# A change to a kernel

A Trainium2 kernel in raw Bass. Each change is traced through the code before it is run; then its result is given, and at the end why.

## The inputs

From the reference program:

~~~python
D_MODEL = 1024
BATCH = 1
SEQ = 128
DEPTH = 1
DEC_BATCH = 1
DEC_SEQ = 512
PAST_LEN = 128
GRID_W = 64
D_MIX = D_MODEL
N_HEADS_A = 8
HEAD_DIM_A = 64
D_ATT = N_HEADS_A * HEAD_DIM_A
WIN_R = 8
WIN_C = 16
Q_BLOCK = 128
D_RNN = D_MODEL // 4
RG_BLOCKS = 4
RG_BLK = D_RNN // RG_BLOCKS
RG_CONV = 4
RG_C = 8.0
D_HY = D_MODEL // 4
HY_ORDER = 2
HY_CONV = 3
POS_EMB_DIM = 33
FILTER_HIDDEN = 64
N_GROUPS = 4
EXPERTS_PER_GROUP = 4
N_EXPERTS = N_GROUPS * EXPERTS_PER_GROUP
D_EXPERT = 256
TOP_K = 2
D_IN = 3 * D_ATT + 2 * D_RNN + 3 * D_HY
ALPHA = (2.0 * DEPTH) ** 0.25
OUT_SCALE = (8.0 * DEPTH) ** -0.25
LN_EPS = 1e-5
F32 = jnp.float32
kernel_name = 'hybrid_natten_rglru_hyena_hmoe_step'
~~~

## The kernel

This version passes the check below. Parts that the changes do not touch are left out, as marked.

~~~python
import math
from contextlib import ExitStack
import numpy as np
import concourse.bass as bass
from concourse import mybir
P = 128
D = 1024
KT = D // P
NCTX, NLAT = 128, 512
NTOK = NCTX + NLAT
TT = NTOK // P
H, HD = 8, 64
GRID, ROWS = 64, 8
WIN_R, WIN_C = 8, 16
NHY = 256
NE, NG, EPG, FE = 16, 4, 4, 256
MIN_TILES = 2 * NTOK // P
MAX_TILES = 26
ALPHA = 2.0 ** 0.25
LN_EPS = 1e-5
HIDDEN = 64
FEATS = 33
WPC = 256
RING = 3
NMOD1 = 16
NMOD2 = 32
BIG = 1e30
DCPAD = 63
HALF = NTOK // 2
HROWS = (HALF - NCTX) // GRID
LATW = [256, 384, 384, 256]
KEY0 = [0, 0, 1, 2]
COLOFF = [0, -16, -16, -16]
_COLS = {}
def _layout():
    at = 0
    for name, n in (("b_mod", NMOD1), ("rg_cw", 8), ("rg_cb", 2), ("ba", 4), ("bx", 4), ("lam", 4), ("h0", 4),
                    ("hy_cw", 18), ("hy_cb", 6), ("hy_b1", 1), ("hy_b2", 1), ("freq", 2),
                    ("negt", 5), ("not0", 1), ("dc_lat", 1), ("ds_lat", 1), ("dc_ctx", 1), ("ds_ctx", 1),
                    ("iota4", 4), ("iota26", 26), ("even13", 13)):
        _COLS[name] = (at, n)
        at += n
    return at
NPAR = _layout()
def build(nc, t):
    F = mybir.dt.float32
    I32 = mybir.dt.int32
    ALU = mybir.AluOpType
    ACT = mybir.ActivationFunctionType
    AX = mybir.AxisListType
    V, S, G, T = nc.vector, nc.scalar, nc.gpsimd, nc.tensor
    ctx = ExitStack()
    with ctx:
        def sem(name):
            return ctx.enter_context(nc.semaphore(name))
        ARENA = 52900
        def split_view(name, at, *dims):
            with nc.sbuf_tensor(name + "_before", [P, at], F), \
                    nc.sbuf_tensor(name, [P, dims[0] * dims[1]], mybir.dt.float32r) as a:
                return a[:, :].rearrange("p (a b) -> p a b", a=dims[0])
        SM = 1504
        MTAT = SM + RING * KT * WPC
        UTLAT = MTAT + KT * NTOK + TT * D + 11264 + 4 * NTOK
        UTH = [split_view(f"u_high{k}", MTAT + k * NTOK, 1, NTOK)[:, 0, :] for k in range(KT)]
        UTL = [split_view(f"u_low{k}", UTLAT + k * NTOK, 1, NTOK)[:, 0, :] for k in range(KT)]
        WL = [split_view(f"w_low{q}", SM + q * KT * WPC, KT, WPC) for q in range(2)]
        WH = [split_view(f"w_high{q}", SM + 2 * KT * WPC + q * KT * P, KT, P) for q in range(2)]
        arena = ctx.enter_context(nc.sbuf_tensor("arena", [P, ARENA], F))
        eids = ctx.enter_context(nc.sbuf_tensor("expert_of_tile", [P, MAX_TILES], I32))
        npair = ctx.enter_context(nc.sbuf_tensor("tile_pairs", [P, 1], I32))
        slots = ctx.enter_context(nc.sbuf_tensor("slots", [P, 2 * TT], I32))
        tokid = ctx.enter_context(nc.sbuf_tensor("token_ids", [P, TT], I32))
        zeroid = ctx.enter_context(nc.sbuf_tensor("zero_ids", [P, MAX_TILES], I32))
        toks = ctx.enter_context(nc.sbuf_tensor("token_of_slot", [P, MAX_TILES], I32))
        tokc = ctx.enter_context(nc.sbuf_tensor("token_of_slot_now", [P, 2], I32))
        B = [ctx.enter_context(nc.psum_tensor(f"bank{i}", [P, 512], F)) for i in range(8)]
        class Region:
            def __init__(self, start, size):
                self.at, self.end = start, start + size
            def take(self, *dims):
                n = 1
                for d in dims:
                    n *= d
                a = arena[:, self.at:self.at + n]
                self.at += n
                assert self.at <= self.end, (self.at, self.end)
                if len(dims) == 2:
                    a = a.rearrange("p (a b) -> p a b", a=dims[0])
                elif len(dims) == 3:
                    a = a.rearrange("p (a b c) -> p a b c", a=dims[0], b=dims[1])
                return a
        base = Region(0, 1700)
        ident = base.take(P)
        upper = base.take(P)
        ones = base.take(P)
        params = base.take(NPAR)
        cond = base.take(KT, 2)
# ... lines 98 to 100 left out
        modc = base.take(2 * NMOD1)
# ... lines 102 to 115 left out
        MT = Region(MTAT, KT * NTOK).take(KT, NTOK)
        LATE = MTAT + KT * NTOK
        xr_ = Region(LATE, TT * D)
        X = xr_.take(TT, D)
        xr2 = Region(LATE, TT * D)
        HYT = xr2.take(TT, 3 * NHY)
        GATE = xr2.take(2, NTOK)
        h1 = Region(xr_.end, 11264)
        HC = h1.take(4, 512)
        HS = h1.take(4, 512)
        HDm = h1.take(512)
        HCc = h1.take(512)
        HSc = h1.take(512)
        HDc = h1.take(512)
        RT = h1.take(4, 2, NTOK)
        RTC = RT.rearrange("p a b c -> p (a b c)")
        UTF = RTC.rearrange("p (k n) -> p k n", k=KT)
        mrow1 = RTC[0:2, 0:P * NMOD1]
        mrow2 = RTC[0:2, 0:P * NMOD2]
        h2 = Region(xr_.end, 11264)
        BM = [h2.take(4, 384) for _ in range(2)]
        masks = h2.take(256 + 384 + 256)
        TS = [h2.take(512) for _ in range(2)]
        PR = [h2.take(512) for _ in range(2)]
        PTs = [h2.take(512) for _ in range(2)]
        OS = [h2.take(512) for _ in range(2)]
        assert h2.at + D <= h1.end
        ZERO = arena[:, h1.end - D:h1.end]
        f1 = Region(h1.end, 11532)
        EV = f1.take(TT, 512)
        OD = f1.take(TT, 512)
        WN = f1.take(D)
        HF = f1.take(NTOK)
        FA = f1.take(NTOK)
        FB = f1.take(NTOK)
# ... lines 151 to 155 left out
        NXR = NTOK + 6
        f2 = Region(h1.end, 11532)
        VC = arena[:, f2.at:f2.at + 4 * NTOK].rearrange("p (a b) -> p a b", a=4)
        assert UTLAT == f2.at + 4 * NTOK
        ZA = f2.take(TT, NHY)
        ZB = f2.take(TT, NHY)
        YA = f2.take(TT, NHY)
        YB = f2.take(TT, NHY)
        VT = f2.take(TT, 512)
        KTt = f2.take(4, NTOK)
        XRP = f2.take(2, NXR)
        NK = XRP.rearrange("p a b -> p (a b)")[:, 0:512]
        q_ = Region(f1.end, 20000)
        NHP = NTOK + 4
        qh = Region(q_.at, 4 * NHP)
        HYP = [qh.take(NHP) for _ in range(2)]
        HYC = [qh.take(NHP) for _ in range(2)]
        QT = q_.take(4, NTOK)
        q_.at = qh.end
        cKT = q_.take(4, P)
        cV = q_.take(512)
        XC = q_.take(2, NXR - 3)
# ... lines 178 to 202 left out
        LO = late.take(TT, 20)
# ... lines 204 to 206 left out
        MH, SL, SX = (late.take(TT, NE) for _ in range(3))
        TC, TI = (late.take(NE) for _ in range(2))
        EI = late.take(MAX_TILES, NE)
        EJ = late.take(MAX_TILES)
# ... lines 211 to 226 left out
        def ycols(ft):
            return YA[:, ft, :], YB[:, ft, :], ZA[:, ft, :], ZB[:, ft, :]
        def skz(i):
            return ZA[:, i, :]
        def col(name, i=0, rows=P):
            a = _COLS[name][0] + i
            return params[0:rows, a:a + 1]
# ... lines 234 to 239 left out
        piece_used = sem("piece_used")
# ... lines 241 to 291 left out
        m1_ev = sem("m1_ev")
        m1_mm = sem("m1_mm")
        mb_in = sem("mb_in")
        mr_ev = sem("mr_ev")
        mr_st = sem("mr_st")
# ... lines 297 to 372 left out
        mod_scr, u2_scr, tok_scr, y_scr = t["mod_scr"], t["u2_scr"], t["tok_scr"], t["y_scr"]
        hy0, xr0, gate0, q0, k0, v0 = 2048, 1536, 1792, 0, 512, 1024
        pieces = [("w_mod", WPC * i) for i in range(8)]
        pieces += [("w_in", hy0), ("w_in", hy0 + 256), ("w_in", hy0 + 512), ("w_in", xr0), ("w_in", gate0),
                   ("w_in", q0), ("w_in", q0 + 256), ("w_in", k0), ("w_in", k0 + 256),
                   ("w_in", v0), ("w_in", v0 + 256)]
        pieces += [("w_mod", 2048 + WPC * i) for i in range(16)]
        def wait_used(eng, p):
            if p < 8:
                eng.wait_ge(piece_used, p + 1)
            elif p < 19:
                eng.wait_ge(proj_mm, 2 * (p - 8) + 2)
            else:
                eng.wait_ge(piece_used, 8 + p - 18)
        slot_of = [n % 2 if 8 <= n < 19 else n % RING for n in range(len(pieces))]
        def wait_piece(eng, n):
            eng.wait_ge(ring_in[slot_of[n]], 16 * slot_of[:n + 1].count(slot_of[n]))
        def mod2_bank(p):
            return B[p % 3][0:2, 0:WPC]
        block = ctx.enter_context(nc.Block())
        @block.sync
        def _(eng):
            eng.wait_ge(ld_filt, 16 * 5)
            for n, (name, c0) in enumerate(pieces):
                former = [q for q in range(n) if slot_of[q] == slot_of[n]]
                if n == 20:
                    wait_used(eng, 18)
                elif former:
                    wait_used(eng, former[-1])
                eng.dma_start(ring[slot_of[n]][:, :, :],
                              t[name].rearrange("(k p) n -> p k n", p=P)[:, :, c0:c0 + WPC]
                              ).then_inc(ring_in[slot_of[n]], 16)
                if 3 <= n < 3 + TT:
                    i = n - 3
                    eng.dma_start(X[:, i, :], t["x"][i * P:(i + 1) * P, :]).then_inc(ld_x[i], 16)
            eng.wait_ge(hyo_mm, 2)
            eng.wait_ge(rg_fin, 1)
            for p in range(4):
                eng.dma_start(wo[p], t["w_out"].rearrange("(k p) n -> p k n", p=P)[:, :, p * WPC:(p + 1) * WPC]
                              ).then_inc(wo_in, 16)
            eng.wait_ge(yz_rdy, 1)
            for k in range(MIN_TILES, MAX_TILES):
                eng.dma_start(y_scr[k * P:(k + 1) * P, :], ZERO).then_inc(yz_st, 16)
            eng.wait_ge(ot_ev, 5)
            eng.wait_ge(hyo_ev, 4)
            eng.wait_ge(k_st, 48)
            eng.wait_ge(yz_st, 16 * (MAX_TILES - MIN_TILES))
            for i in range(TT):
                eng.dma_start(X1[:, i, :], t["x"][i * P:(i + 1) * P, :]).then_inc(ld_x[i], 16)
            eng.wait_ge(mix_mm, 2 * TT)
            eng.wait_ge(slots_rdy, 2)
            np_ = eng.value_load(npair[0:1, 0:1], min_val=1, max_val=MAX_TILES // 2)
            with eng.Fori(0, np_) as i:
                for j in range(2):
                    e = eng.value_load(eids[0:1, bass.ds(i * 2 + j, 1)], min_val=0, max_val=NE - 1)
                    row = eng.snap(e * D)
                    rowd = eng.snap(e * FE)
                    free = eng.snap(i * 2 + j + 1)
                    eng.wait_ge(gu_mm, free)
                    eng.dma_start(wgu[j][:, :, 0:FE],
                                  t["moe_w_gate"][bass.ds(row, D), :].rearrange("(k p) n -> p k n", p=P)
                                  ).then_inc(wgu_in[j], 16)
                    eng.dma_start(wgu[j][:, :, FE:2 * FE],
                                  t["moe_w_up"][bass.ds(row, D), :].rearrange("(k p) n -> p k n", p=P)
                                  ).then_inc(wgu_in[j], 16)
                    eng.wait_ge(tok_in, 16)
                    eng.wait_ge(dn_mm, free)
                    eng.dma_start(wdn[j][:, :, :],
                                  t["moe_w_down"][bass.ds(rowd, FE), :].rearrange("(k p) n -> p k n", p=P)
                                  ).then_inc(wdn_in[j], 16)
            for i in range(TT):
                if i < TT - 1:
                    eng.wait_ge(fin_rdy, i + 1)
                else:
                    eng.wait_ge(fin_last, 1)
                eng.dma_start(t["y"][i * P:(i + 1) * P, :], X1[:, i, :]).then_inc(out_st, 16)
            eng.wait_ge(out_st, 16 * TT)
# ... lines 450 to 452 left out
            def after(s, v=1):
                count[s] = count.get(s, 0) + v
                eng.wait_ge(s, count[s])
            def step(ins):
                ins.then_inc(po, 1)
                after(po)
# ... lines 459 to 469 left out
            def low_half(m):
                eng.wait_ge(wh_rdy, m + 1)
                w = slice((m % 2) * P, (m % 2 + 1) * P)
                s_ = slot_of[8 + m // 2]
                G.tensor_tensor(WL[s_][:, :, w], ring[s_][:, :, w], WH[m % 2].bitcast(F), ALU.subtract
                                ).then_inc(wl_rdy, 1)
# ... lines 476 to 572 left out
        def _(eng):
            count = {}
            def after(s, v=1):
                count[s] = count.get(s, 0) + v
                eng.wait_ge(s, count[s])
            def step(ins):
                ins.then_inc(ac, 1)
                after(ac)
            for dst, name in ((ident, "ident"), (upper, "upper"), (ones, "ones"), (params, "params"),
                              (cond, "cond"), (wrt, "wrt")):
                eng.dma_start(dst, t[name]).then_inc(ld_small, 16)
            eng.dma_start(brt, t["brt"].partition_broadcast(P)).then_inc(ld_small, 16)
            eng.dma_start(tokid[:, :], t["tokid"]).then_inc(ld_small, 16)
            eng.dma_start(feats[0:FEATS, :], t["feats"]).then_inc(ld_filt, 16)
            eng.dma_start(w1[0:FEATS, :], t["hy_w1"]).then_inc(ld_filt, 16)
            eng.dma_start(w2[0:HIDDEN, :], t["hy_w2"]).then_inc(ld_filt, 16)
            eng.dma_start(w3[0:HIDDEN, :], t["hy_w3"]).then_inc(ld_filt, 16)
            eng.dma_start(decay, t["decay"].partition_broadcast(P)).then_inc(ld_filt, 16)
            eng.wait_ge(ld_small, 16 * 8)
            S.activation(sig, cond, ACT.Tanh, scale=0.5).then_inc(cond_rdy, 1)
            after(cond_rdy)
            eng.wait_ge(sp_in, 1)
            S.activation(sp[:, 1, :], sp[:, 1, :], ACT.Exp, scale=-1.0).then_inc(sp_exp, 1)
            after(sp_exp)
            for layer in range(2):
                eng.wait_ge(filt_arg, layer + 1)
                S.activation(HF[0:HIDDEN, :], FA[0:HIDDEN, :], ACT.Sin).then_inc(filt_sin, 1)
                after(filt_sin)
                for b in (2 * layer, 2 * layer + 1):
                    eng.wait_ge(piece_used, 2 * b + 2)
                    S.activation(mrow1[:, 512 * b:512 * (b + 1)], B[4 + b][0:2, :], ACT.Copy).then_inc(m1_ev, 1)
                    after(m1_ev)
            eng.dma_start(dft, t["dft"]).then_inc(ld_dft, 16)
            eng.dma_start(cKT, t["cache_kT"]).then_inc(ld_attn, 16)
            eng.dma_start(cV, t["cache_v"]).then_inc(ld_attn, 16)
            eng.dma_start(rgw, t["rgw"]).then_inc(ld_attn, 16)
            eng.dma_start(skip, t["skip"].partition_broadcast(P)).then_inc(ld_attn, 16)
            eng.wait_ge(ld_filt, 16 * 5)
            step(S.activation(decay, decay, ACT.Abs))
# ... lines 612 to 616 left out
            def x_hat(tiles):
                eng.wait_ge(xhat_in, 1)
                for i in tiles:
                    S.activation(X[:, i, :], X[:, i, :], ACT.Identity, scale=rstd[:, i:i + 1], bias=nmr[:, i:i + 1]
                                 ).then_inc(xhat_rdy, 1)
                    after(xhat_rdy)
            def high_half(m):
                if m < 2:
                    eng.wait_ge(piece_used, 6)
                else:
                    eng.wait_ge(proj_mm, m - 1)
                wait_piece(eng, 8 + m // 2)
                S.activation(WH[m % 2], ring[slot_of[8 + m // 2]][:, :, (m % 2) * P:(m % 2 + 1) * P], ACT.Copy
                             ).then_inc(wh_rdy, 1)
# ... lines 631 to 676 left out
            def hyt_copy(c):
                eng.wait_ge(hyt_mm, c + 1)
                step(S.activation(HYT[:, 1:TT, c * P:(c + 1) * P],
                                  B[5][:, :].rearrange("p (t c) -> p t c", t=4), ACT.Copy))
                S.activation(HYT[:, 0, c * P:(c + 1) * P], B[6][:, 0:P], ACT.Copy).then_inc(hyt_ev, 1)
                after(hyt_ev)
            def rg_tanh(c):
                for m in range(4 * c, 4 * c + 4):
                    gate, e = (m % 4) // 2, m % 2
                    eng.wait_ge(rg_mm, m + 1)
                    if m == 4 * c and c == 1:
                        eng.wait_ge(rg_out, 1)
                    hb = hbias[:, 4 * gate + 2 * e + c:4 * gate + 2 * e + c + 1]
                    step(S.activation(RT[:, gate, e, NCTX:NTOK], B[7 if m % 2 == 0 else 0][:, :], ACT.Tanh,
                                      scale=0.5, bias=hb))
                    S.activation(RT[:, gate, e, 0:NCTX], B[5 + m % 2][:, 0:NCTX], ACT.Tanh,
                                 scale=0.5, bias=hb).then_inc(rg_th, 1)
                    after(rg_th)
            def rg_exp(c):
                eng.wait_ge(rg_la, c + 1)
                step(S.activation(RT[:, 2, :, :], RT[:, 0, :, :], ACT.Tanh, scale=-1.0))
                S.activation(RT[:, 0, :, :], RT[:, 0, :, :], ACT.Exp).then_inc(rg_au, 1)
                after(rg_au)
            def rg_root(c):
                eng.wait_ge(rg_q, c + 1)
                S.activation(RT[:, 2, :, :], RT[:, 2, :, :], ACT.Sqrt, scale=2.0).then_inc(rg_sq, 1)
                after(rg_sq)
# ... lines 704 to 759 left out
            eng.wait_ge(nk_ev, 1)
            eng.dma_start(t["new_k"], NK).then_inc(k_st, 16)
            eng.wait_ge(v_ev, TT)
            eng.dma_start(t["new_v"], VT[:, 0, :]).then_inc(k_st, 16)
            eng.wait_ge(rg_fin, 1)
            eng.dma_start(t["new_state"], hstate).then_inc(k_st, 16)
            eng.dma_start(mrow2, t["b_mod2"].partition_broadcast(2)).then_inc(mb_in, 16)
            eng.wait_ge(mr_ev, 16)
            eng.dma_start(mod_scr, mrow2).then_inc(mr_st, 16)
            for c in range(2):
                eng.wait_ge(hyo_mm, c + 1)
                step(S.activation(MT[:, 6 + c, NCTX:NTOK], B[3 + c][:, :], ACT.Copy))
                S.activation(MT[:, 6 + c, 0:NCTX], B[5 + c][:, 0:NCTX], ACT.Copy).then_inc(hyo_ev, 2)
                after(hyo_ev, 2)
            def ot_copy(blk):
                eng.wait_ge(ot_mm, blk + 1)
                src = B[6 + blk % 2]
                if blk == 0:
                    S.activation(MT[:, 0:4, 0:NCTX], src[:, :].rearrange("p (k c) -> p k c", k=4), ACT.Copy
                                 ).then_inc(ot_ev, 1)
                    after(ot_ev)
                else:
                    for k in range(4):
                        last = S.activation(
                            MT[:, k, NCTX:NTOK].rearrange("p (r c) -> p c r", r=ROWS)[:, 16 * (blk - 1):16 * blk, :],
                            src[:, k * P:(k + 1) * P].rearrange("p (c r) -> p c r", r=ROWS)[:, ::-1, :], ACT.Copy)
                    last.then_inc(ot_ev, 1)
                    after(ot_ev)
            for u in range(40 + 1):
                if u < 40:
                    w = P if u < 8 else LATW[(u - 8) // 8] + P
                    eng.wait_ge(mx_rdy, u + 1)
                    if u == 0:
                        eng.wait_ge(mr_st, 16)
                    if u >= 2:
                        eng.wait_ge(pt_mm, u - 1)
                    S.activation(PR[u % 2][:, 0:w], TS[u % 2][:, 0:w], ACT.Exp, bias=soft[:, 0, u:u + 1],
                                 accum_out=soft[:, 1, u:u + 1]).then_inc(p_rdy, 1)
                    after(p_rdy)
                if u >= 1:
# ... lines 800 to 803 left out
                        eng.wait_ge(pv_mm, q - 1)
                    S.activation(PTs[q % 2][:, 0:w], B[2 + q % 2][:, 0:w], ACT.Copy).then_inc(pt_ev, 1)
                    after(pt_ev)
                    if q % 8 == 7 and q >= 15:
                        ot_copy(q // 8 - 1)
            ot_copy(4)
            eng.wait_ge(mr_st, 16)
            eng.wait_ge(ot_ev, 5)
            eng.wait_ge(hyo_ev, 4)
            eng.wait_ge(k_st, 48)
            eng.wait_ge(yz_st, 16 * (MAX_TILES - MIN_TILES))
            for c in range(2):
                eng.dma_start(g1b[:, c, :], mod_scr[c, 0:D].partition_broadcast(P)).then_inc(ld_g1, 16)
            for dst, name in ((l1g, "ln1_g"), (l1b, "ln1_b"), (l2g, "ln2_g"), (l2b, "ln2_b")):
                eng.dma_start(dst, t[name].partition_broadcast(P)).then_inc(ld_late, 16)
            for m, dst in ((1, sh2b), (2, sc2b), (3, g2b)):
                for c in range(2):
                    if m == 3 and c == 1:
                        break
                    eng.dma_start(dst[:, c, :], mod_scr[c, m * D:(m + 1) * D].partition_broadcast(P)
                                  ).then_inc(ld_late, 16)
            eng.dma_start(g2b[:, 1, :], mod_scr[1, 3 * D:4 * D].partition_broadcast(P)).then_inc(ld_g2, 16)
            def u2t_copy(i):
                for b in range(2):
                    eng.wait_ge(u2t_mm, 2 * i + b + 1)
                    S.activation(U2T[:, 4 * b:4 * b + 4, i * P:(i + 1) * P],
                                 B[4 + b][:, :].rearrange("p (a b) -> p a b", a=4), ACT.Copy).then_inc(u2t_ev, 1)
                    after(u2t_ev)
# ... lines 832 to 854 left out
            with eng.Fori(0, np_) as i:
                for j in range(2):
                    xt_done = eng.snap(i * 2 + j + 3)
                    one = eng.snap(i * 2 + j + 1)
                    eng.wait_ge(xt_mm, xt_done)
                    eng.wait_ge(gu_mm, one)
                    S.activation(xgT[j][:, 0:4, :], B[2 * j][:, :].rearrange("p (a b) -> p a b", a=4), ACT.Copy
                                 ).then_inc(xt_evA, 1)
                for j in range(2):
                    done = eng.snap(i * 2 + j + 3)
                    one = eng.snap(i * 2 + j + 1)
                    eng.wait_ge(gu_mm, done)
                    eng.wait_ge(ht_mm, one)
                    S.activation(hh[j][:, 0, :], B[4 + j][:, 0:FE], ACT.Tanh, scale=0.5).then_inc(th_rdy, 1)
                for j in range(2):
                    done = eng.snap(i * 2 + j + 3)
                    one = eng.snap(i * 2 + j + 1)
                    eng.wait_ge(ht_mm, done)
                    eng.wait_ge(dn_mm, one)
                    S.activation(hT[j][:, :, :], B[6][:, 0:2 * P].rearrange("p (a b) -> p a b", a=2), ACT.Copy
                                 ).then_inc(ht_ev, 1)
# ... lines 876 to 885 left out
            def first_expert(i):
                eng.wait_ge(ga_in[i], 32)
                S.activation(ga[:, i, :], ga[:, i, :], ACT.Copy, scale=wts[:, i, 0:1]).then_inc(ga_w, 1)
                after(ga_w)
# ... lines 890 to 904 left out
        def _(eng):
            mm = T.matmul
            def piece(p):
                wait_piece(eng, p)
                return ring[slot_of[p]]
            def rows(w, dst):
                for k in range(KT):
                    last = mm(dst, cond[:, k, :], w[:, k, :], start=(k == 0), stop=(k == KT - 1))
                last.then_inc(piece_used, 1)
            eng.wait_ge(ld_filt, 16 * 5)
            eng.wait_ge(ld_small, 16 * 8)
            for layer in range(2):
                if layer:
                    eng.wait_ge(filt_sin, 1)
                w = w2[0:HIDDEN, :] if layer else w1[0:FEATS, :]
                x = HF[0:HIDDEN, :] if layer else feats[0:FEATS, :]
                mm(B[2 * layer][0:HIDDEN, :], w, x[:, NCTX:NTOK], start=True, stop=True)
                mm(B[2 * layer + 1][0:HIDDEN, 0:NCTX], w, x[:, 0:NCTX], start=True, stop=True).then_inc(filt_mm, 1)
                if layer == 0:
                    eng.wait_ge(modc_in, 1)
                for p in range(4 * layer, 4 * layer + 4):
                    rows(piece(p), B[4 + p // 2][0:2, WPC * (p % 2):WPC * (p % 2 + 1)])
            for b in range(4):
                eng.wait_ge(m1_ev, b + 1)
                for a in range(4 * b, 4 * b + 4):
                    last = T.transpose(B[0][:, 2 * a:2 * a + 2], mrow1[:, a * P:(a + 1) * P], ident[0:2, 0:2])
            last.then_inc(m1_mm, 1)
            eng.wait_ge(filt_sin, 2)
            for i in range(TT):
                if i >= 2:
                    eng.wait_ge(eo_win, i - 1)
                for c in range(2):
                    last = mm(B[4 + 2 * (i % 2) + c][:, :], HF[0:HIDDEN, i * P:(i + 1) * P],
                              w3[0:HIDDEN, 512 * c:512 * (c + 1)], start=True, stop=True)
                last.then_inc(h3_mm, 1)
# ... lines 940 to 942 left out
            g = 0
            def spec(lhs, parts, rows=P):
                nonlocal g
                if g >= 4:
                    eng.wait_ge(spec_ev, g - 3)
                for a, (l, r) in enumerate(zip(lhs, parts)):
                    last = mm(B[g % 4][0:rows, :], l, r, start=(a == 0), stop=(a == len(lhs) - 1))
                last.then_inc(spec_mm, 1)
                g += 1
# ... lines 952 to 973 left out
            def hyt(c):
                eng.wait_ge(hyc_rdy, c + 1)
                if c:
                    eng.wait_ge(hyt_ev, c)
                for i in range(TT):
                    a = 0 if i == 0 else 2 + P * i
                    dst = B[6][:, 0:P] if i == 0 else B[5][:, (i - 1) * P:i * P]
                    last = T.transpose(dst, HYC[c % 2][:, a:a + P], ident)
                last.then_inc(hyt_mm, 1)
            def rg_gates(c):
                for m in range(4 * c, 4 * c + 4):
                    gate, e = (m % 4) // 2, m % 2
                    if m >= 2:
                        eng.wait_ge(rg_th, m - 1)
                    w = rgw[:, 4 * gate + 2 * e + c, :]
                    mm(B[7 if m % 2 == 0 else 0][:, :], w, XC[:, c, 3 + NCTX:3 + NTOK], start=True, stop=True)
                    mm(B[5 + m % 2][:, 0:NCTX], w, XC[:, c, 0:NCTX], start=True, stop=True).then_inc(rg_mm, 1)
            for m in range(22):
                if m >= 2:
# ... lines 993 to 1014 left out
            for i in range(TT):
# ... lines 1016 to 1018 left out
                for c in range(4):
                    last = T.transpose(B[1 + i % 4][:, c * P:(c + 1) * P], VC[:, c, i * P:(i + 1) * P], ident)
                last.then_inc(v_mm, 1)
            eng.wait_ge(v_ev, TT)
            for c in range(4):
                last = T.transpose(B[1][:, c * P:(c + 1) * P], KTt[:, c, 0:NCTX], ident)
            last.then_inc(nk_mm, 1)
            def mod2(p0, p1):
                for p in range(p0, p1):
                    if p >= 3:
                        eng.wait_ge(mr_ev, p - 2)
                    rows(piece(19 + p), mod2_bank(p))
            def forward(o):
                for ft in range(5):
                    if o:
                        eng.wait_ge(z_next, 5)
                    bank = B[3 + ft]
                    if ft < 4:
                        for q, mat in ((0, Cm), (1, Sf if ft == 0 else Sm)):
                            cc = 0 if q and ft == 0 else ft * P
                            for a in range(4):
                                last = mm(bank[:, q * NHY:(q + 1) * NHY], mat[:, a, cc:cc + P],
                                          HYT[:, 1 + a, 0:NHY], start=(a == 0), stop=(a == 3))
                    else:
                        mm(bank[:, 0:NHY], Cc, HYT[:, 0, 0:NHY], start=True, stop=True)
                        last = mm(bank[:, NHY:2 * NHY], Sfc, HYT[:, 0, 0:NHY], start=True, stop=True)
                    last.then_inc(z_mm, 1)
            def inverse(o):
# ... lines 1047 to 1075 left out
            def scores(u):
                h = u % 8
                r = slice(64 * (h % 2), 64 * (h % 2) + 64)
                if u >= 2:
                    eng.wait_ge(s_read, u - 1)
                if u < 8:
                    last = mm(B[u % 2][:, 0:P], QT[r, h // 2, 0:NCTX], KTt[r, h // 2, 0:NCTX], start=True, stop=True)
                else:
                    b = u // 8 - 1
                    q = QT[r, h // 2, NCTX + (3 - b) * P:NCTX + (4 - b) * P]
                    k0_ = NCTX + KEY0[b] * P
                    mm(B[u % 2][:, 0:LATW[b]], q, KTt[r, h // 2, k0_:k0_ + LATW[b]], start=True, stop=True)
                    last = mm(B[u % 2][:, LATW[b]:LATW[b] + P], q, cKT[r, h // 2, :], start=True, stop=True)
                last.then_inc(s_mm, 1)
            def ptrans(u):
                nt = 1 if u < 8 else LATW[u // 8 - 1] // P + 1
                eng.wait_ge(p_rdy, u + 1)
                if u >= 2:
                    eng.wait_ge(pt_ev, u - 1)
                for a in range(nt):
                    last = T.transpose(B[2 + u % 2][:, a * P:(a + 1) * P], PR[u % 2][:, a * P:(a + 1) * P], ident)
                last.then_inc(pt_mm, 1)
            def pv(u):
# ... lines 1099 to 1108 left out
                for a, v in enumerate(vs):
                    last = mm(B[4 + blk % 2][:, h * HD:(h + 1) * HD], PTs[u % 2][:, a * P:(a + 1) * P], v,
                              start=(a == 0), stop=(a == len(vs) - 1))
                last.then_inc(pv_mm, 1)
            def otrans(blk):
                eng.wait_ge(o_rdy, blk + 1)
                if blk >= 2:
                    eng.wait_ge(ot_ev, blk - 1)
                for c in range(4):
                    last = T.transpose(B[6 + blk % 2][:, c * P:(c + 1) * P], OS[blk % 2][:, c * P:(c + 1) * P], ident)
                last.then_inc(ot_mm, 1)
            eng.wait_ge(mr_ev, 16)
            eng.wait_ge(hyo_ev, 4)
            scores(0)
            for u in range(40):
                if u < 39:
                    scores(u + 1)
                ptrans(u)
# ... lines 1127 to 1132 left out
            def u2trans(i):
                eng.wait_ge(u2_rdy, i + 1)
                for b in range(2):
                    if i:
                        eng.wait_ge(u2t_ev, 2 * i + b - 1)
                    for a in range(4):
                        last = T.transpose(B[4 + b][:, a * P:(a + 1) * P], U2[:, i, (4 * b + a) * P:(4 * b + a + 1) * P],
                                           ident)
                    last.then_inc(u2t_mm, 1)
            def logits(i):
                eng.wait_ge(u2t_ev, 2 * i + 2)
                for k in range(KT):
                    last = mm(B[6][:, 20 * i:20 * i + 20], U2T[:, k, i * P:(i + 1) * P], wrt[:, k, :],
                              start=(k == 0), stop=(k == KT - 1))
                last.then_inc(lg_mm, 1)
# ... lines 1148 to 1174 left out
            def hidden_transposed(i, j):
                done = eng.snap(i * 2 + j + 3)
                one = eng.snap(i * 2 + j + 1)
                eng.wait_ge(h_rdy, done)
                eng.wait_ge(ht_ev, one)
                for a in range(2):
                    last = T.transpose(B[6][:, a * P:(a + 1) * P], hh[j][:, 1, a * P:(a + 1) * P], ident)
                last.then_inc(ht_mm, 1)
# ... lines 1183 to 1187 left out
            with eng.Fori(0, np_) as i:
                for j in range(2):
                    one = eng.snap(i * 2 + j + 1)
                    rows = eng.snap(i * 16 + 16)
                    eng.wait_ge(y_evA, one)
                    eng.wait_ge(y_evB, one)
                    eng.wait_ge(xg_in[j], rows)
                    for a in range(KT):
                        last = T.transpose(B[2 * j + a // 4][:, (a % 4) * P:(a % 4 + 1) * P],
                                           xg[j][:, a * P:(a + 1) * P], ident)
                    last.then_inc(xt_mm, 1)
                for j in range(2):
                    one = eng.snap(i * 2 + j + 1)
                    win = eng.snap(i * 32 + 32)
                    eng.wait_ge(xt_evA, one)
                    eng.wait_ge(xt_evB, one)
                    eng.wait_ge(h_rdy, one)
                    eng.wait_ge(wgu_in[j], win)
                    for k in range(KT):
# ... lines 1207 to 1223 left out
        def _(eng):
            count = {}
            def after(s, v=1):
                count[s] = count.get(s, 0) + v
                eng.wait_ge(s, count[s])
            def step(ins):
                ins.then_inc(dv, 1)
                after(dv)
# ... lines 1232 to 1234 left out
            step(stt(sig, sig, 1.0, cond, ALU.add, ALU.mult))
            ts_(cond, sig, 0.5, None, ALU.mult).then_inc(modc_in, 1)
            after(modc_in)
            lam = params[:, _COLS["lam"][0]:_COLS["lam"][0] + 4]
# ... lines 1239 to 1256 left out
            hi = 6.28125
            for layer in range(2):
                eng.wait_ge(filt_mm, layer + 1)
                bcol, fcol = col("hy_b2" if layer else "hy_b1", 0, HIDDEN), col("freq", layer, HIDDEN)
                step(ts_(FA[0:HIDDEN, NCTX:NTOK], B[2 * layer][0:HIDDEN, :], bcol, fcol, ALU.add, ALU.mult))
                step(ts_(FA[0:HIDDEN, 0:NCTX], B[2 * layer + 1][0:HIDDEN, 0:NCTX], bcol, fcol, ALU.add, ALU.mult))
                step(ts_(FB[0:HIDDEN, :], FA[0:HIDDEN, :], 1.0 / (2 * math.pi), magic, ALU.mult, ALU.add))
                step(ts_(FB[0:HIDDEN, :], FB[0:HIDDEN, :], -magic, None, ALU.add))
                step(stt(FA[0:HIDDEN, :], FB[0:HIDDEN, :], -hi, FA[0:HIDDEN, :], ALU.mult, ALU.add))
                step(stt(FA[0:HIDDEN, :], FB[0:HIDDEN, :], -(2 * math.pi - hi), FA[0:HIDDEN, :], ALU.mult, ALU.add))
                ts_(FA[0:HIDDEN, :], FA[0:HIDDEN, :], 3.1415925, -3.1415925, ALU.min, ALU.max).then_inc(filt_arg, 1)
                after(filt_arg)
            eng.wait_ge(m1_mm, 1)
            bm = params[:, 0:NMOD1].unsqueeze(2).to_broadcast([P, NMOD1, 2])
            step(tt_(modc.rearrange("p (a b) -> p a b", b=2), B[0][:, 0:32].rearrange("p (a b) -> p a b", b=2), bm, ALU.add))
            ts_(modc[:, 16:32], modc[:, 16:32], 1.0, None, ALU.add).then_inc(modc_rdy, 1)
            after(modc_rdy)
            for i in range(TT):
                eng.wait_ge(win_rdy, i + 1)
                eng.wait_ge(h3_mm, i + 1)
                b0, b1 = B[4 + 2 * (i % 2)], B[5 + 2 * (i % 2)]
                step(tt_(EV[:, i, :], b0[:, :], WN[:, 0:512], ALU.mult))
                if i < 2:
                    stt(OD[:, i, :], b1[:, :], col("not0"), WN[:, 512:1024], ALU.mult, ALU.mult).then_inc(eo_win, 1)
                    after(eo_win)
                else:
# ... lines 1283 to 1289 left out
            def moments(x, i):
                step(V.bn_stats(stats[:, i, 0:6], x[:, 0:512]))
                step(V.bn_stats(stats[:, i, 6:12], x[:, 512:1024]))
                step(V.bn_aggr(mv[:, i, :], stats[:, i, :]))
                return ts_(rstd[:, i:i + 1], mv[:, i, 1:2], LN_EPS, None, ALU.add)
            def inverse_std(i):
                step(V.reciprocal(rstd[:, i:i + 1], rstd[:, i:i + 1]))
                return stt(nmr[:, i:i + 1], mv[:, i, 0:1], -1.0, rstd[:, i:i + 1], ALU.mult, ALU.mult)
            def normalise(dst, x, i, gain, bias):
                step(V.reciprocal(rstd[:, i:i + 1], rstd[:, i:i + 1]))
                step(stt(dst, x, mv[:, i, 0:1], gain, ALU.subtract, ALU.mult))
                return stt(dst, dst, rstd[:, i:i + 1], bias, ALU.mult, ALU.add)
# ... lines 1302 to 1316 left out
            def u_low(k):
                eng.wait_ge(uth_rdy, k + 1)
                tt_(UTL[k], UTF[:, k, :], UTH[k].bitcast(F), ALU.subtract).then_inc(utl_rdy, 1)
            for k in range(KT):
                eng.wait_ge(ut_mm, k + 1)
                ts_(UTF[:, k, 0:NCTX], B[7 if k % 2 == 0 else 0][:, 0:P], modc[:, 2 * (8 + k):2 * (8 + k) + 1],
                    modc[:, 2 * k:2 * k + 1], ALU.mult, ALU.add).then_inc(ut_ctx, 1)
                after(ut_ctx)
                if k:
                    u_low(k - 1)
            u_low(KT - 1)
            def taps(dst, src, width, wname, nk, wi, stride, bias):
                step(ts_(dst, src[:, 0:width], col(wname, wi), bias, ALU.mult, ALU.add))
                for k in range(1, nk):
                    last = stt(dst, src[:, k:k + width], col(wname, k * stride + wi), dst, ALU.mult, ALU.add)
                    if k < nk - 1:
                        step(last)
                return last
            def rg_chunk(c):
# ... lines 1336 to 1363 left out
                eng.wait_ge(gel_in, 2)
                stt(XC[:, c, 0:NTOK], RT[:, 2, 0, :], 0.5, GATE[:, c, :], ALU.mult, ALU.mult).then_inc(rg_out, 1)
                after(rg_out)
            for m in range(18):
# ... lines 1368 to 1416 left out
            rg_chunk(1)
            eng.wait_ge(rg_out, 2)
            eng.wait_ge(proj_mm, 22)
            V.tensor_copy(MT[:, 4:6, :], XC[:, :, 0:NTOK]).then_inc(rg_fin, 1)
            after(rg_fin)
            def mod2_rows(p0, p1):
                eng.wait_ge(mb_in, 16)
                for p in range(p0, p1):
                    eng.wait_ge(piece_used, 8 + p + 1)
                    dst = mrow2[:, WPC * p:WPC * (p + 1)]
                    one = 1.0 if 8 <= p < 12 else 0.0
                    stt(dst, mod2_bank(p), one, dst, ALU.add, ALU.add).then_inc(mr_ev, 1)
                    after(mr_ev)
            for o in range(2):
                for ft in range(5):
                    eng.wait_ge(z_mm, 5 * o + ft + 1)
                    ya, yb, za, zb = ycols(ft)
                    a, b = B[3 + ft][:, 0:NHY], B[3 + ft][:, NHY:2 * NHY]
                    oc = slice(o * NHY, (o + 1) * NHY)
                    if ft < 4:
                        hc, hs, hd = HC[:, ft, oc], HS[:, ft, oc], (HDm[:, oc] if ft == 0 else HC[:, ft, oc])
# ... lines 1438 to 1458 left out
            for u in range(40 + 2):
                if u < 40:
                    w = P if u < 8 else LATW[u // 8 - 1] + P
                    eng.wait_ge(s_mm, u + 1)
                    if u >= 2:
                        eng.wait_ge(p_rdy, u - 1)
                    if u < 8:
                        if u == 0:
                            eng.wait_ge(y_rdy, 10)
                            eng.wait_ge(mr_st, 16)
                        V.tensor_copy(TS[u % 2][:, 0:P], B[u % 2][:, 0:P]).then_inc(s_read, 1)
                        after(s_read)
                    else:
                        g = (u - 8) // 4
                        eng.wait_ge(bm_rdy, g + 1)
                        lw = w - P
# ... lines 1475 to 1480 left out
                if u >= 2 and (u - 2) % 8 == 7:
# ... lines 1482 to 1486 left out
                    tt_(OS[blk % 2].rearrange("p (h d) -> p h d", h=H), B[4 + blk % 2][:, :].rearrange("p (h d) -> p h d", h=H),
                        soft[:, 2, 8 * blk:8 * blk + 8].unsqueeze(2).to_broadcast([P, H, HD]), ALU.mult).then_inc(o_rdy, 1)
                    after(o_rdy)
            for i in range(TT):
# ... lines 1491 to 1514 left out
            def bc(a, m=4):
                return a.unsqueeze(2).to_broadcast([P, TT, m])
            def first_max(src, hot, mx, tmp, tmp1):
                step(V.tensor_reduce(mx, src, AX.X, ALU.max))
                step(tt_(hot, src, bc(mx), ALU.is_ge))
                step(stt(tmp, hot, -64.0, i4, ALU.mult, ALU.add))
                step(V.tensor_reduce(tmp1, tmp, AX.X, ALU.min))
                step(tt_(hot, tmp, bc(tmp1), ALU.is_equal))
# ... lines 1523 to 1579 left out
            with eng.Fori(0, np_) as i:
                for j in range(2):
                    done = eng.snap(i * 2 + j + 3)
                    one = eng.snap(i * 2 + j + 1)
                    eng.wait_ge(xt_mm, done)
                    eng.wait_ge(gu_mm, one)
                    V.tensor_copy(xgT[j][:, 4:8, :], B[2 * j + 1][:, :].rearrange("p (a b) -> p a b", a=4)
                                  ).then_inc(xt_evB, 1)
                for j in range(2):
                    one = eng.snap(i * 2 + j + 1)
                    eng.wait_ge(th_rdy, one)
                    stt(hh[j][:, 0, :], hh[j][:, 0, :], 1.0, B[4 + j][:, 0:FE], ALU.add, ALU.mult).then_inc(hg_rdy, 1)
                    eng.wait_ge(hg_rdy, one)
                    stt(hh[j][:, 1, :], hh[j][:, 0, :], 0.5, B[4 + j][:, FE:2 * FE], ALU.mult, ALU.mult).then_inc(h_rdy, 1)
                for j in range(2):
                    done = eng.snap(i * 2 + j + 3)
# ... lines 1596 to 1615 left out
    def tables(L):
        k = np.arange(L)
        ang = 2.0 * np.pi * ((k[:, None] * k[None, :]) % (2 * L)) / (2 * L)
        return np.cos(ang), np.sin(ang), 1.0 - 2.0 * (k % 2)
    out = []
    c, s, alt = tables(NLAT)
    tiles = lambda m: m.reshape(4, P, -1).transpose(1, 0, 2).reshape(P, -1)
# ... lines 1623 to 1634 left out
def features():
    out = []
    for L in (NCTX, NLAT):
        pos = np.arange(L, dtype=np.float32)
        tl = np.linspace(0.0, 1.0, L, dtype=np.float32)
        bands = (FEATS - 1) // 2
        f = np.linspace(1e-4, bands - 1, bands, dtype=np.float32)
        ang = np.float32(2.0 * math.pi / L) * pos[:, None] * f[None, :]
        out.append(np.concatenate([tl[:, None], np.cos(ang), -np.sin(ang)], -1).T)
    return np.ascontiguousarray(np.concatenate(out, 1).astype(np.float32))
def window_masks():
    out = []
    for b in (0, 1, 3):
        qc = 16 * b + 15 - np.arange(P) // ROWS
        kc = 16 * KEY0[b] + np.arange(LATW[b]) // ROWS
        start = np.clip(qc - WIN_C // 2, 0, GRID - WIN_C)
        inside = (kc[None, :] >= start[:, None]) & (kc[None, :] < start[:, None] + WIN_C)
        out.append(np.where(inside, 0.0, -BIG))
    return np.concatenate(out, 1).astype(np.float32)
def kernel(**inputs):
# ... lines 1655 to 1658 left out
    def cols(x):
        return x.reshape(-1, P).T
    def pad64(x):
        return np.concatenate([x.reshape(1, -1).T, np.zeros((P - HIDDEN, x.size // HIDDEN), f32)], 0)
# ... lines 1663 to 1666 left out
    rep = lambda v: np.tile(np.asarray(v, f32)[None, :], (P, 1))
# ... lines 1668 to 1678 left out
    params = np.concatenate([parts[n].astype(f32) for n in _COLS], 1)
# ... lines 1680 to 1710 left out
    for name, v in host.items():
        v = np.ascontiguousarray(v)
        arrays["in_" + name] = v
        t[name] = nc.dram_tensor("in_" + name, v.shape, mybir.dt.from_np(v.dtype), kind="ExternalInput").ap()
    F = mybir.dt.float32
    outs = {"y": (NTOK, D), "new_k": (P, H * HD), "new_v": (P, H * HD), "new_state": (P, 4)}
    for name, shape in outs.items():
        t[name] = nc.dram_tensor("out_" + name, shape, F, kind="ExternalOutput").ap()
    for name, shape, dt in (("mod_scr", (2, P * NMOD2), F), ("u2_scr", (NTOK, D), F), ("y_scr", (MAX_TILES * P, D), F),
                            ("tok_scr", (MAX_TILES * P, 1), mybir.dt.int32)):
        t[name] = nc.dram_tensor(name, shape, dt, kind="Internal").ap()
# ... lines 1722 to 1727 left out
~~~

## The check

Each version is built for the chip and then run in the instruction-level simulator with its race detector on. The run must end, and the outputs must be finite and agree with the reference within bounds. A version can fail by a data race, a semaphore race, a deadlock, NaN or inf, wrong values, a read of memory that it has not written, or a refusal by the build. The simulator fills memory that was never written with NaN and refuses most reads of bytes that still belong to an earlier tile. The race detector takes semaphore waits and drains, with what follows from them, as order. Queue order serves between TensorE's matmuls and transposes, except in the row-tile case below; on another engine it does not order a compute instruction's write after an earlier compute instruction's read, whatever the distance. It also counts as data races, when nothing orders them, two engines on one PSUM bank and 32-partition quadrant, reads included; two matmuls from different row tiles of one tiling mode into one bank and quadrant; and two Pool instructions in which different Q7 cores both read or both write the same 16 partitions, the cores being counted from each operand's start partition. A wait on an engine's compute instruction covers its earlier compute instructions. Most reads of SBUF or PSUM bytes last written under another tensor's name are refused, padding included.

## Change 1, to the kernel above

~~~diff
--- before.py
+++ after.py
@@ -130,8 +130,8 @@
         RT = h1.take(4, 2, NTOK)
         RTC = RT.rearrange("p a b c -> p (a b c)")
         UTF = RTC.rearrange("p (k n) -> p k n", k=KT)
-        mrow1 = RTC[0:2, 0:P * NMOD1]
-        mrow2 = RTC[0:2, 0:P * NMOD2]
+        mrow1 = [RTC[32 * g:32 * g + 2, 0:P * NMOD1 // 2] for g in range(2)]
+        mrow2 = [RTC[32 * g:32 * g + 2, 0:P * NMOD2 // 2] for g in range(2)]
         h2 = Region(xr_.end, 11264)
         BM = [h2.take(4, 384) for _ in range(2)]
         masks = h2.take(256 + 384 + 256)
@@ -387,8 +387,10 @@
         slot_of = [n % 2 if 8 <= n < 19 else n % RING for n in range(len(pieces))]
         def wait_piece(eng, n):
             eng.wait_ge(ring_in[slot_of[n]], 16 * slot_of[:n + 1].count(slot_of[n]))
-        def mod2_bank(p):
-            return B[p % 3][0:2, 0:WPC]
+        def mod1_bank(p, g):
+            return B[4 + p // 4][32 * g:32 * g + 2, P * (p % 4):P * (p % 4 + 1)]
+        def mod2_bank(p, g):
+            return B[p % 3][32 * g:32 * g + 2, 0:P]
         block = ctx.enter_context(nc.Block())
         @block.sync
         def _(eng):
@@ -598,9 +600,10 @@
                 eng.wait_ge(filt_arg, layer + 1)
                 S.activation(HF[0:HIDDEN, :], FA[0:HIDDEN, :], ACT.Sin).then_inc(filt_sin, 1)
                 after(filt_sin)
-                for b in (2 * layer, 2 * layer + 1):
-                    eng.wait_ge(piece_used, 2 * b + 2)
-                    S.activation(mrow1[:, 512 * b:512 * (b + 1)], B[4 + b][0:2, :], ACT.Copy).then_inc(m1_ev, 1)
+                for g in range(2):
+                    eng.wait_ge(piece_used, 4 * layer + 4)
+                    S.activation(mrow1[g][:, 512 * layer:512 * (layer + 1)], B[4 + layer][32 * g:32 * g + 2, :], ACT.Copy
+                                 ).then_inc(m1_ev, 1)
                     after(m1_ev)
             eng.dma_start(dft, t["dft"]).then_inc(ld_dft, 16)
             eng.dma_start(cKT, t["cache_kT"]).then_inc(ld_attn, 16)
@@ -763,9 +766,14 @@
             eng.dma_start(t["new_v"], VT[:, 0, :]).then_inc(k_st, 16)
             eng.wait_ge(rg_fin, 1)
             eng.dma_start(t["new_state"], hstate).then_inc(k_st, 16)
-            eng.dma_start(mrow2, t["b_mod2"].partition_broadcast(2)).then_inc(mb_in, 16)
-            eng.wait_ge(mr_ev, 16)
-            eng.dma_start(mod_scr, mrow2).then_inc(mr_st, 16)
+            for g in range(2):
+                for r in range(2):
+                    eng.dma_start(mrow2[g][r:r + 1, :].rearrange("o (p n) -> o p n", n=P),
+                                  t["b_mod2"].rearrange("(o p h n) -> h o p n", o=1, h=2, n=P)[g]).then_inc(mb_in, 16)
+            eng.wait_ge(mr_ev, 32)
+            for g in range(2):
+                eng.dma_start(mod_scr.rearrange("r (p h n) -> h r p n", h=2, n=P)[g],
+                              mrow2[g].rearrange("r (p n) -> r p n", n=P)).then_inc(mr_st, 16)
             for c in range(2):
                 eng.wait_ge(hyo_mm, c + 1)
                 step(S.activation(MT[:, 6 + c, NCTX:NTOK], B[3 + c][:, :], ACT.Copy))
@@ -790,7 +798,7 @@
                     w = P if u < 8 else LATW[(u - 8) // 8] + P
                     eng.wait_ge(mx_rdy, u + 1)
                     if u == 0:
-                        eng.wait_ge(mr_st, 16)
+                        eng.wait_ge(mr_st, 32)
                     if u >= 2:
                         eng.wait_ge(pt_mm, u - 1)
                     S.activation(PR[u % 2][:, 0:w], TS[u % 2][:, 0:w], ACT.Exp, bias=soft[:, 0, u:u + 1],
@@ -807,7 +815,7 @@
                     if q % 8 == 7 and q >= 15:
                         ot_copy(q // 8 - 1)
             ot_copy(4)
-            eng.wait_ge(mr_st, 16)
+            eng.wait_ge(mr_st, 32)
             eng.wait_ge(ot_ev, 5)
             eng.wait_ge(hyo_ev, 4)
             eng.wait_ge(k_st, 48)
@@ -909,7 +917,8 @@
                 return ring[slot_of[p]]
             def rows(w, dst):
                 for k in range(KT):
-                    last = mm(dst, cond[:, k, :], w[:, k, :], start=(k == 0), stop=(k == KT - 1))
+                    for g in range(2):
+                        last = mm(dst[g], cond[:, k, :], w[:, k, g * P:(g + 1) * P], start=(k == 0), stop=(k == KT - 1))
                 last.then_inc(piece_used, 1)
             eng.wait_ge(ld_filt, 16 * 5)
             eng.wait_ge(ld_small, 16 * 8)
@@ -923,11 +932,12 @@
                 if layer == 0:
                     eng.wait_ge(modc_in, 1)
                 for p in range(4 * layer, 4 * layer + 4):
-                    rows(piece(p), B[4 + p // 2][0:2, WPC * (p % 2):WPC * (p % 2 + 1)])
-            for b in range(4):
-                eng.wait_ge(m1_ev, b + 1)
-                for a in range(4 * b, 4 * b + 4):
-                    last = T.transpose(B[0][:, 2 * a:2 * a + 2], mrow1[:, a * P:(a + 1) * P], ident[0:2, 0:2])
+                    rows(piece(p), [mod1_bank(p, g) for g in range(2)])
+            for b in range(2):
+                eng.wait_ge(m1_ev, 2 * b + 2)
+                for a in range(8 * b, 8 * b + 8):
+                    r = slice(32 * (a % 2), 32 * (a % 2) + 2)
+                    last = T.transpose(B[a % 2][:, 2 * (a // 2):2 * (a // 2) + 2], mrow1[a % 2][:, (a // 2) * P:(a // 2 + 1) * P], ident[r, r])
             last.then_inc(m1_mm, 1)
             eng.wait_ge(filt_sin, 2)
             for i in range(TT):
@@ -1026,8 +1036,8 @@
             def mod2(p0, p1):
                 for p in range(p0, p1):
                     if p >= 3:
-                        eng.wait_ge(mr_ev, p - 2)
-                    rows(piece(19 + p), mod2_bank(p))
+                        eng.wait_ge(mr_ev, 2 * (p - 2))
+                    rows(piece(19 + p), [mod2_bank(p, g) for g in range(2)])
             def forward(o):
                 for ft in range(5):
                     if o:
@@ -1117,7 +1127,7 @@
                 for c in range(4):
                     last = T.transpose(B[6 + blk % 2][:, c * P:(c + 1) * P], OS[blk % 2][:, c * P:(c + 1) * P], ident)
                 last.then_inc(ot_mm, 1)
-            eng.wait_ge(mr_ev, 16)
+            eng.wait_ge(mr_ev, 32)
             eng.wait_ge(hyo_ev, 4)
             scores(0)
             for u in range(40):
@@ -1267,8 +1277,10 @@
                 ts_(FA[0:HIDDEN, :], FA[0:HIDDEN, :], 3.1415925, -3.1415925, ALU.min, ALU.max).then_inc(filt_arg, 1)
                 after(filt_arg)
             eng.wait_ge(m1_mm, 1)
-            bm = params[:, 0:NMOD1].unsqueeze(2).to_broadcast([P, NMOD1, 2])
-            step(tt_(modc.rearrange("p (a b) -> p a b", b=2), B[0][:, 0:32].rearrange("p (a b) -> p a b", b=2), bm, ALU.add))
+            for g in range(2):
+                bm = params[:, g:NMOD1:2].unsqueeze(2).to_broadcast([P, NMOD1 // 2, 2])
+                step(tt_(modc.rearrange("p (a g b) -> p g a b", g=2, b=2)[:, g], B[g][:, 0:16].rearrange("p (a b) -> p a b", b=2),
+                         bm, ALU.add))
             ts_(modc[:, 16:32], modc[:, 16:32], 1.0, None, ALU.add).then_inc(modc_rdy, 1)
             after(modc_rdy)
             for i in range(TT):
@@ -1420,13 +1432,14 @@
             V.tensor_copy(MT[:, 4:6, :], XC[:, :, 0:NTOK]).then_inc(rg_fin, 1)
             after(rg_fin)
             def mod2_rows(p0, p1):
-                eng.wait_ge(mb_in, 16)
+                eng.wait_ge(mb_in, 64)
                 for p in range(p0, p1):
                     eng.wait_ge(piece_used, 8 + p + 1)
-                    dst = mrow2[:, WPC * p:WPC * (p + 1)]
                     one = 1.0 if 8 <= p < 12 else 0.0
-                    stt(dst, mod2_bank(p), one, dst, ALU.add, ALU.add).then_inc(mr_ev, 1)
-                    after(mr_ev)
+                    for g in range(2):
+                        dst = mrow2[g][:, P * p:P * (p + 1)]
+                        stt(dst, mod2_bank(p, g), one, dst, ALU.add, ALU.add).then_inc(mr_ev, 1)
+                        after(mr_ev)
             for o in range(2):
                 for ft in range(5):
                     eng.wait_ge(z_mm, 5 * o + ft + 1)
@@ -1465,7 +1478,7 @@
                     if u < 8:
                         if u == 0:
                             eng.wait_ge(y_rdy, 10)
-                            eng.wait_ge(mr_st, 16)
+                            eng.wait_ge(mr_st, 32)
                         V.tensor_copy(TS[u % 2][:, 0:P], B[u % 2][:, 0:P]).then_inc(s_read, 1)
                         after(s_read)
                     else:
~~~

### Trace

1. Hunks in order.
 - Layout: `mrow1` and `mrow2` become lists of two views, partitions 0:2 and 32:34 of `RTC`, 1024 and 2048 columns wide.
 - Banks: `mod1_bank(p, g)` is `B[4 + p // 4]` at partition 32g. `mod2_bank(p, g)` is `B[p % 3]` at partition 32g. Both are 128 columns wide.
 - Scalar: per layer, two copies of 512 columns into `mrow1[g]`; `m1_ev` still +1 each.
 - Scalar: four `b_mod2` DMAs on `mb_in`, a wait of `mr_ev` 32, two `mod_scr` DMAs on `mr_st`, and later waits of 32.
 - Tensor: `rows` issues two matmuls per k, there are sixteen transposes into `B[0]` and `B[1]`, and `mod2` waits on `2 * (p - 2)`.
 - Tensor: `scores(0)` follows `mr_ev` 32.
 - Vector: two adds into `modc`, `mod2_rows` runs two `stt` per piece, and the waits are `mb_in` 64 and `mr_st` 32.

2. Is `rows` legal and correct? `mm(dst[g], cond[:, k, :], w[:, k, g * P:(g + 1) * P], ...)` has K=128, two stationary columns, 128 moving columns and output `[2,128]`. For g=1 the output starts at partition 32, which is column tile (0,32). The Trainium skill's TensorE page takes the column tile from the output's start partition and allows 0/32/64/96. Row tile 0 spans all 128 rows in both cases, so there are no different row tiles. The operands keep the dtype they had.

3. Do the two open groups damage each other? At k=0 the order is g=0 start, g=1 start; then both add up to k=7. They share a bank. The skill's PSUM page gives the zero region as the 2 KiB bank times the quadrants written, and calls groups in different quadrants of one bank independent. M=2 at 0 touches quadrant 0, and M=2 at 32 touches quadrant 1. For p=1, start clears bits over the bank, but p=0's columns are finished and their data stays. Closed.

4. First-stage pieces and waits. Layer 0 runs p=0..3 into `B[4]`, columns 0, 128, 256 and 384; layer 1 runs p=4..7 into `B[5]`. `piece_used` rises once per piece, on k=7, g=1; a wait on it covers the earlier g=0 matmuls. Scalar waits `4 * layer + 4`, that is 4 then 8, and reads all 512 columns of rows 32g and 32g+1. For layer 0 those were all written by p=0..3. TensorE meanwhile moves to `B[2]`, `B[3]` and `B[5]`, not `B[4]`.

5. Could these waits deadlock? Layer 0's Scalar copies need pieces 0..3, which need `modc_in` and the ring. TensorE's layer 1 needs `filt_sin` 1, issued before the copies. Piece 3 reuses a ring slot after `piece_used` 1, which does not depend on `m1_ev`. The old code already waited for 4 at b=1. No cycle appears.

6. Transposes. b=0 waits `m1_ev` 2 and handles a=0..7; b=1 waits 4 and handles a=8..15. a=0 reads `mrow1[0]` columns 0:128 into `B[0][:, 0:2]`. a=7 reads `mrow1[1]` columns 384:512 into `B[1][:, 6:8]`, already covered by layer 0's copies. a=15 reads `mrow1[1]` columns 896:1024 into `B[1][:, 14:16]`. `ident[r, r]` with r=32:34 is a 2 by 2 identity on the same partitions as the data.

7. Row tiles: is there a bank conflict? Even a uses row tile 0 and always `B[0]`; odd a uses row tile 32 and always `B[1]`. No bank receives both. Earlier writes to `B[0]` and `B[1]` came from layer 0's filter matmuls. Vector reads them before `filt_arg` 1, which precedes `filt_sin` 1 and `m1_ev`, so b=0's wait orders both read and write. The increment sits on a=15, in the other row tile from a=14. The skill's TensorE page says matmuls complete in program order, and the check says such a wait covers earlier instructions.

8. Who next writes `B[1]` after Vector's new read? The h3 matmuls use `B[4]`..`B[7]`, and their first use of `B[4]`/`B[5]` follows `m1_ev` 4. `spec` uses `B[0]`..`B[3]`; its leading waits are left out. Vector finishes both `modc` adds through `step` before any `eo_win`, at the same place where `B[0]` was read before, so the old order for `B[0]` extends to `B[1]`.

9. `modc` indices. The view `"p (a g b) -> p g a b"` with g=2, b=2 gives element 4a'+2g+b, which is 2(2a'+g)+b. Chunk 2a'+g came from piece a', half g. `params[:, g:NMOD1:2]` gives 8 biases for g=0 (0..14) and for g=1 (1..15). `B[g][:, 0:16]` reshapes to 8 by 2. Shapes and order agree, and all 16 columns were written.

10. Bias DMAs. The destination view is `[1,16,128]`. The source `(o p h n)` with o=1, h=2, n=128 over 4096 elements gives p=16 and, after `[g]`, `[1,16,128]`. The host's shape is left out, but `partition_broadcast(2)` into a `[2,4096]` tile fits a vector. The SBUF side steps partitions in dim 0 only. Four increments of 16 make 64, the only value waited for in printed lines, so no partial completion can meet it.

11. Are partitions 32:34 free at that time? The DMAs follow `rg_fin` 1. `RT` was used on all 128 partitions before, and that same wait protected rows 0:2. Relative to `xr_.end`, `RT` begins at 6144, so `mrow2` covers 6144..8192. `PR` ends at 6016, `PTs` is 6016..7040, `OS` 7040..8064, and `ZERO` starts at 10240. Thus `PTs` and `OS` overlap it and `ZERO` does not.

12. `mod2` loop. p=0,1,2 fill banks 0,1,2. p=3 waits `mr_ev` 2, meaning both halves of p=0 were read from `B[0]`. p=7 waits 10, covering p=4. p=15 waits 26, covering p=12. Vector waits `piece_used` 8+p+1 and writes `mrow2[g][:, P * p:P * (p + 1)]`, ending at 2048. Each `stt` has one PSUM input and one SBUF input, both starting at partition 32g. Total `mr_ev` is 32.

13. Could another user of `B[0..2]` meet quadrant 1? `inverse` is partly left out. The printed `B[1]` transposes of `v` and `KTt`, earlier users, write all 128 partitions. Quadrant 0 already needed the same order. `scores(0)` waits 32, closing the end and the change to 64-row tiles.

14. Store. `mod_scr` viewed as `h r p n` and `[g]` gives `[2,16,128]`, address 256p+128g+n, matching piece p, half g. The source is `[2,16,128]`. The DMAs write disjoint bytes after `mr_ev` 32. Together they reach `mr_st` 32, and Scalar waits for that before its first `PR`, hence before `PTs`, and again before reading `mod_scr`. Vector waits 32 at u=0, before any `OS`. The `+1` range `8 <= p < 12` is unchanged.

15. Weighing: every count, index and bank examined agrees. The riskiest new access is the pair of interleaved accumulation groups in one bank, closed by the 32g output partition in `mod1_bank` and `mod2_bank`. The next is the row-tile-32 transpose, closed by `B[a % 2]`. A stale wait in an omitted line remains possible but is not shown. The forecast is that the version will pass.

Verdict before the run: it passes the check (chance of passing: 83 in 100).

### Result

The version passed the check. It also gave the right result on a Trainium2 chip.

## Why change 1 passed

A near version failed with a data race:

~~~text
PsumBankConflict: PSUM bank conflict (core 0): PE WRITE(bank0) and the earlier PE WRITE(bank0) both use PSUM bank 0, partitions 0-31, and nothing orders them: the earlier instruction is PE instruction #133 and engine PE is only synchronized with PE instructions through #84. PSUM collision: two Tensor Engine matmuls from different row tiles (stationary operands at SBUF partitions 0 and 32, tiling mode 32x128) write the same PSUM bank quadrant (partitions 0-127 and 0-127) without ordering. The PE array runs different row tiles of one tiling mode concurrently; on trn2 this is NRT error 1004 (PSUM_COLLISION) at 4 or more fp32 columns per matmul and silently wrong sums at 1-2 columns.
[cut]
~~~

From that version to this one:

~~~diff
--- before.py
+++ after.py
@@ -938,5 +938,5 @@
                 for a in range(8 * b, 8 * b + 8):
                     r = slice(32 * (a % 2), 32 * (a % 2) + 2)
-                    last = T.transpose(B[0][:, 2 * a:2 * a + 2], mrow1[a % 2][:, (a // 2) * P:(a // 2 + 1) * P], ident[r, r])
+                    last = T.transpose(B[a % 2][:, 2 * (a // 2):2 * (a // 2) + 2], mrow1[a % 2][:, (a // 2) * P:(a // 2 + 1) * P], ident[r, r])
             last.then_inc(m1_mm, 1)
             eng.wait_ge(filt_sin, 2)
@@ -1278,6 +1278,8 @@
                 after(filt_arg)
             eng.wait_ge(m1_mm, 1)
-            bm = params[:, 0:NMOD1].unsqueeze(2).to_broadcast([P, NMOD1, 2])
-            step(tt_(modc.rearrange("p (a b) -> p a b", b=2), B[0][:, 0:32].rearrange("p (a b) -> p a b", b=2), bm, ALU.add))
+            for g in range(2):
+                bm = params[:, g:NMOD1:2].unsqueeze(2).to_broadcast([P, NMOD1 // 2, 2])
+                step(tt_(modc.rearrange("p (a g b) -> p g a b", g=2, b=2)[:, g], B[g][:, 0:16].rearrange("p (a b) -> p a b", b=2),
+                         bm, ALU.add))
             ts_(modc[:, 16:32], modc[:, 16:32], 1.0, None, ALU.add).then_inc(modc_rdy, 1)
             after(modc_rdy)
~~~

The riskiest place is the sixteen transposes. `mrow1` now starts at partition 0 or 32, so `mrow1[a % 2]` with `ident[r, r]` alternates between row tiles 0 and 32, and every output covers all 128 partitions.

The rule comes from the Trainium skill's PSUM page and from the message: different row tiles of one tiling mode may not write one bank and quadrant unordered, and disjoint columns do not help. `B[a % 2][:, 2 * (a // 2):2 * (a // 2) + 2]` gives each row tile its own bank: even `a` only `B[0]`, odd `a` only `B[1]`. The vector loop reads `B[g][:, 0:16]` after `m1_mm` 1.

The near version wrote both parities to `B[0][:, 2 * a:2 * a + 2]`. Its message names PE writes to bank 0 with stationary operands at partitions 0 and 32, mode 32x128. It prints no source line, so the exact pair is only likely two neighbouring transposes. They are two columns wide, the size for which the message gives silently wrong sums. The near version on a chip: not run.

In the old kernel `mrow1` stood only at partitions 0:2, so all sixteen transposes used one row tile.

The interleaved `rows` groups are safe for another reason: both take all 128 rows, and their outputs lie in quadrants 0 and 1.

The trace in hindsight. Step 7 decided it: even `a` stays in `B[0]`, odd `a` in `B[1]`, and the earlier filter writes are ordered through `m1_ev`. Recounted and right: a=15 reads columns 896:1024 and writes `B[1][:, 14:16]`, p=15 waits 26, `mr_ev` ends at 32, `mb_in` at 64.

Step 15 ranks the interleaved groups above the transposes; the near version failed at the latter. Step 8 leaned on left-out `spec` waits, though the printed `eo_win` wait at i=2 already puts TensorE behind both `modc` adds. Step 13 left `inverse` open and step 10 the host shape of `b_mod2`; the pass in the simulator settles both for the checker, and the separate chip run gave the right result.

To carry over. When a change moves the inputs of transposes or matmuls to partitions 0 and 32, list the row tile, the tiling mode and the PSUM bank of each one and check that two row tiles of one tiling mode never write one bank and quadrant unordered, even in separate columns.
